# A change to a kernel

A Trainium2 kernel in Tile for eight cores. Each change is traced through the code before it is run; then its result is given, and at the end why.

## The inputs

From the reference program:

~~~python
D_MODEL = 1024
BATCH = 1
SEQ = 1024
DEPTH = 1
D_MIX = D_MODEL
ROPE_THETA = 500000.0
Q_BLOCK = 128
NSA_HEADS = 8
NSA_KV_GROUPS = 2
NSA_HPG = NSA_HEADS // NSA_KV_GROUPS
NSA_HEAD_DIM = 64
NSA_ROPE_DIM = NSA_HEAD_DIM // 4
CMP_BLOCK = 32
CMP_STRIDE = 16
CMP_HIDDEN = 4 * NSA_HEAD_DIM
SLC_BLOCK = 64
SLC_TOPK = 16
WINDOW = 512
FORCE_SCORE = 1e9
MLA_HEADS = 8
MLA_NOPE_DIM = 64
MLA_ROPE_DIM = 32
MLA_V_DIM = 64
MLA_Q_RANK = 384
MLA_KV_RANK = 256
D_FF = 2816
ALPHA = (2.0 * DEPTH) ** 0.25
BETA = (8.0 * DEPTH) ** -0.25
N_MOD = 9
EPS = 1e-5
NSA_Q = NSA_HEADS * NSA_HEAD_DIM
NSA_KV = NSA_KV_GROUPS * NSA_HEAD_DIM
NSA_GATE = 3 * NSA_HEADS
IN_SIZES = [NSA_Q] + [NSA_KV] * 6 + [NSA_GATE, MLA_Q_RANK, MLA_KV_RANK, MLA_ROPE_DIM]
D_IN = sum(IN_SIZES)
kernel_name = "hymba_nsa_mla_macaron_deepnorm_adaln"
~~~

The reference program's inputs, by name, type and shape, before any split over the cores:

~~~text
x: bfloat16 [1, 1024, 1024]
c: bfloat16 [1, 1024]
w_ada: bfloat16 [1, 1024, 9216]
b_ada: bfloat16 [1, 9216]
ln_g: bfloat16 [1, 3, 1024]
ln_b: bfloat16 [1, 3, 1024]
ffn1_wg: bfloat16 [1, 1024, 2816]
ffn1_wu: bfloat16 [1, 1024, 2816]
ffn1_wd: bfloat16 [1, 2816, 1024]
w_in: bfloat16 [1, 1024, 1976]
cmp_k_pos: bfloat16 [1, 32, 64]
cmp_k_w1: bfloat16 [1, 2048, 256]
cmp_k_w2: bfloat16 [1, 256, 64]
cmp_v_pos: bfloat16 [1, 32, 64]
cmp_v_w1: bfloat16 [1, 2048, 256]
cmp_v_w2: bfloat16 [1, 256, 64]
mla_q_norm: bfloat16 [1, 384]
mla_kv_norm: bfloat16 [1, 256]
mla_w_uq: bfloat16 [1, 384, 768]
mla_w_ukv: bfloat16 [1, 256, 1024]
w_out: bfloat16 [1, 1024, 1024]
ffn2_wg: bfloat16 [1, 1024, 2816]
ffn2_wu: bfloat16 [1, 1024, 2816]
ffn2_wd: bfloat16 [1, 2816, 1024]
~~~

## The kernel

This version passes the check below. Parts that the changes do not touch are left out, as marked.

~~~python
import contextlib
import ml_dtypes
import numpy as np
import concourse.bass as bass
from concourse import mybir
from concourse.replica_groups import get_cc_xor_peer_info
AX = ("core_a", "core_b", "hbm")
BF, F16, F32 = mybir.dt.bfloat16, mybir.dt.float16, mybir.dt.float32
AF, OP = mybir.ActivationFunctionType, mybir.AluOpType
AXX = mybir.AxisListType.X
ALPHA = 2.0 ** 0.25
EPS = 1e-5
NEG = -1e30
G8 = [list(range(8))]
def input_shard_spec():
    return {"x": (None, ("core_a", "core_b"), None), "c": (None, AX), "w_ada": (None, AX, None), "ffn1_wg": (None, None, "hbm"), "ffn1_wu": (None, None, "hbm"),
            "ffn1_wd": (None, "hbm", None)}
def tables():
    pos = np.arange(1024, dtype=np.float32)[:, None]
    def cs(half):
        inv = (np.float32(500000.0) ** (-np.arange(half, dtype=np.float32) / np.float32(half))).astype(np.float32)
        ang = pos * inv[None, :]
        return np.cos(ang).astype(np.float32), np.sin(ang).astype(np.float32)
    c8, s8 = cs(8)
    c16, s16 = cs(16)
    rope = np.concatenate([c8, c8, -s8, s8, c16, c16, -s16, s16], 1).astype(np.float32)
    return rope, np.eye(128).astype(ml_dtypes.bfloat16), np.eye(128, dtype=np.float16)
def kernel(tc, ins, outs):
    nc = tc.nc
    PE, ACT, DVE, POOL, SP = nc.tensor, nc.scalar, nc.vector, nc.gpsimd, nc.sync
# ... lines 31 to 33 left out
    idb_d = nc.inline_tensor(idb_np, name="idb_d")
    idf_d = nc.inline_tensor(idf_np, name="idf_d")
    pid = nc.sync.partition_id()
    es = contextlib.ExitStack()
    with es:
        P = es.enter_context(tc.sbuf_pool(name="P", bufs=1))
        TMP = es.enter_context(tc.sbuf_pool(name="TMP", bufs=2))
        def bc(ap, axis, n):
            s = list(ap.shape)
            s.insert(axis, n)
            return ap.unsqueeze(axis).to_broadcast(s)
        def allgather(dst, src, pat):
            with tc.collective(replica_groups=G8, shared_outs=[dst], sems=1) as cc:
                (s,) = cc.sems
                inc = cc.remote_dma_broadcast_einops(dst, src, remote_sem=s, repeat=pat)
                trig = cc.last_trigger
                cc.wait_inc(s, inc, acquire=[dst])
            return trig
        def alltoall(*pairs):
            with tc.collective(replica_groups=G8, shared_outs=[d for d, _ in pairs], sems=1) as cc:
                (s,) = cc.sems
                inc = sum(cc.remote_dma_broadcast_einops(d, x, remote_sem=s, rearrange="R p S f -> S p R f") for d, x in pairs)
                trig = cc.last_trigger
                cc.wait_inc(s, inc, acquire=[d for d, _ in pairs])
            return trig
        def pair_exchange(dst, src):
            with tc.collective(replica_groups=G8, shared_outs=[dst], sems=1, alternate_barrier_sems=True) as cc:
                (s,) = cc.sems
                n = None
                for arm in tc.SwitchCoreId([mybir.EngineType.Pool]):
                    peer = get_cc_xor_peer_info(arm.logical, 1, node_id_4=arm.node_id_4)
                    cc.remote_dma(dst, src, remote_sem=s, pid=peer.peer_pid, routing_id=peer.peer_routing_id, dma_engine_mask=peer.peer_dma_mask)
                    cnt = bin(peer.peer_dma_mask).count("1")
                    assert n in (None, cnt)
                    n = cnt
                cc.wait_inc(s, n, acquire=[dst])
        def sync_after(ins, after):
            tc.add_manual_dep(ins.ins, after.ins.name, mybir.DependencyInfo(mybir.DependencyClass.Sync, mybir.DependencyReason.DATA), reason="bulk load behind exchange")
        chain = [None]
        def load(out, in_, after=None):
            if chain[0] is None:
                r = SP.dma_start(out=out, in_=in_)
            else:
                with tc.issue_after(chain[0].ins):
                    r = SP.dma_start(out=out, in_=in_)
            chain[0] = r
            if after is not None:
                sync_after(r, after)
            return r
        def gather_rank0(dst, src, parts):
            aps = [dst[:, 1:8, a:b] for a, b in parts]
            with tc.collective(replica_groups=G8, shared_outs=[dst], sems=len(parts), alternate_barrier_sems=True) as cc:
                for arm in tc.SwitchCoreId([mybir.EngineType.Pool]):
                    me = arm.logical % 8
                    total = 0
                    for r in range(1, 8):
                        base = arm.logical - me
                        back = get_cc_xor_peer_info(base + r, r, node_id_4=arm.node_id_4)
                        total += bin(back.peer_dma_mask).count("1")
                        if r == me:
# ... lines 94 to 101 left out
        def warm(ps, tag, bufs, n, w, after=None):
            t = ps.tile([128, 512], F32, name="warm", tag=tag, bufs=bufs)
            with tc.issue_after(after.ins) if after is not None else contextlib.nullcontext():
                for _ in range(n):
                    PE.matmul(t[:, 0:w], ones[:, 0:128], (ones if w == 128 else wsrc)[:, 0:w], start=True, stop=True)
        def preload(after, name):
            with tc.issue_after(after.ins):
                ACT.preload_act_table_set(name)
        idf = P.tile([128, 128], F16, name="idf")
        cbf = P.tile([128, 640 + 512], BF, name="cbf")
        cmt = P.tile([128, 1024], BF, name="cmt")
        rp = P.tile([128, 96], F32, name="rp")
        cin = P.tile([128, 1], BF, name="cin")
        csl = P.tile([128, 1], BF, name="csl")
        ctmp = P.tile([128, 1], F32, name="ctmp")
        rows = P.tile([128, 128], BF, name="rows")
        rows2 = P.tile([64, 128], BF, name="rows2")
        posr = P.tile([32, 128], BF, name="posr")
        cst = P.tile([128, 128], F32, name="cst")
        posT = P.tile([128, 32], BF, name="posT")
        ones = P.tile([128, 128], BF, name="ones")
        wsrc = P.tile([128, 512], BF, name="wsrc")
        idb = cbf[:, 0:128]
        mq, mqt, wq, wqt = (cbf[:, 128 * i:128 * (i + 1)] for i in range(1, 5))
        cmq = cbf[:, 640:1152].rearrange("p (i n) -> p i n", n=64)
        pa = tc.psum_pool(name="pa", bufs=1)
        ps = pa.__enter__()
        W = tc.sbuf_pool(name="W", bufs=1, reuse_waits="tile")
        WP = W.__enter__()
        sq1, sks, skw = (WP.tile([128, 8, 128], F16, name=n) for n in ("sq1", "sks", "skw"))
        sv1 = WP.tile([128, 8, 132], F16, name="sv1")
        sq2, sk2 = (WP.tile([128, 8, 128], F16, name=n) for n in ("sq2", "sk2"))
        sv2 = WP.tile([128, 8, 66], F16, name="sv2")
        wuq = WP.tile([128, 3, 768], BF, name="wuq")
        wukv = WP.tile([128, 2, 1024], BF, name="wukv")
        win = WP.tile([128, 8, 1976], BF, name="win")
        Fp = tc.sbuf_pool(name="F", bufs=1, side="right")
        F = Fp.__enter__()
        wad = F.tile([128, 9216], BF, name="wad")
        xown = ins["x"][0, bass.ds((pid % 2) * 128, 128), :]
        load(cin[:], ins["c"][0, :].unsqueeze(1))
        ACT.preload_act_table_set("exp_and_others")
        ACT.dma_start(out=wad[:, 0:2048], in_=ins["w_ada"][0, :, 0:2048])
        ACT.dma_start(out=idb, in_=idb_d[:, :])
        ACT.dma_start(out=rows[0:72, :], in_=ins["b_ada"][0].rearrange("(j p) -> j p", p=128))
        DVE.memset(ones[:], 2.0 ** -10)
        POOL.memset(wsrc[:], 2.0 ** -10)
        mod = P.tile([128, 72], F32, name="mod")
        der = P.tile([128, 14, 8], F32, name="der")
        xa = P.tile([128, 8, 128], F32, name="xa")
        uT = P.tile([128, 8, 128], F16, name="uT")
        zt = P.tile([128, 8, 128], F16, name="zt")
        zz = P.tile([128, 8, 128], BF, name="zz")
        w2 = P.tile([128, 2, 2, 64], BF, name="w2")
# ... lines 156 to 159 left out
        lb = [cst[:, 96 + 8 * i:104 + 8 * i] for i in range(3)]
        wi = ins["w_in"][0].rearrange("(k p) f -> p k f", p=128)
        def ring_tile(pool, n):
            return pool.tile([128, 8, 256], BF, name="rt", tag="ring", bufs=n)
        lth = [None]
        def ffn(gs, us, ds, ps, hT, side, gus, crow, rst, rs):
            for f in range(11):
                if f < len(gus):
                    gu = AP_.tile([128, 2, 2, 128], F32, name="gub", bufs=2)
                    for q in range(4):
                        lmm = PE.matmul(gus[f][:, q // 2, q % 2], crow[f][:, 128 * q:128 * q + 128], rst[:], start=False, stop=q == 3)
                    DVE.tensor_tensor(gu[:], gus[f], bc(bc(rs[:], 1, 2), 1, 2), OP.mult)
                else:
                    gu = ps.tile([128, 2, 2, 128], F32, name="gu", tag="gu", bufs=2)
                    for wi_, ws in ((0, gs), (1, us)):
                        for m in range(2):
                            for k in range(8):
                                lmm = PE.matmul(gu[:, wi_, m], ws[f][:, k, 128 * m:128 * m + 128], uT[:, k], start=k == 0, stop=k == 7)
                th = TMP.tile([128, 2, 128], F32, name="th")
                lt = ACT.activation(th[:], gu[:, 0], AF.Tanh, scale=0.5)
                tg = TMP.tile([128, 2, 128], F32, name="tg")
                DVE.scalar_tensor_tensor(tg[:], th[:], 1.0, gu[:, 0], OP.add, OP.mult)
                DVE.tensor_tensor(hT[:, 2 * f:2 * f + 2], tg[:], gu[:, 1], OP.mult)
                if f in side:
                    side[f](lmm, lt)
                if f == 5:
                    lth[0] = lt
            preload(lt, "natural_log_exp_and_others")
        def ln(emit, gate, ps, nwarm=0, pre=None, mid=None, rst=None):
            s = ps.tile([128, 2, 128], F32, name="s", tag="t", bufs=2)
            def stats(k):
                for q, src in ((0, zt), (1, zz)):
                    for kk in (k - 1, k):
                        lm = PE.matmul(s[:, q], ones[:], src[:, kk], start=q == 0 and kk == 0, stop=q == 1 and kk == 7)
                return lm
            for k in range(8):
                y = emit(k)
                DVE.scalar_tensor_tensor(zt[:, k], y, gate[:, k:k + 1], xa[:, k], OP.mult, OP.add)
                if pre:
                    pre(k)
                if k % 2:
                    ACT.activation(zz[:, k - 1:k + 1], zt[:, k - 1:k + 1], AF.Square)
                    if k > 1:
                        stats(k - 2)
            if mid:
                mid(0, None)
            lm = stats(7)
            if mid:
                mid(1, lm)
            if nwarm:
                warm(ps, "t", 2, nwarm, 512, lm)
            msq = TMP.tile([128, 128], F32, name="msq")
            mu = TMP.tile([128, 128], F16, name="mu")
            rs = TMP.tile([128, 128], F16, name="rs")
            ACT.activation(msq[:], s[:, 0], AF.Square)
            ACT.copy(mu[:], s[:, 0])
            DVE.scalar_tensor_tensor(msq[:], s[:, 1], EPS, msq[:], OP.add, OP.subtract)
            ACT.activation(msq[:], msq[:], AF.Ln)
            le = ACT.activation(rs[:], msq[:], AF.Exp, scale=-0.5)
            if rst is not None:
                ACT.activation(rst[32:33], msq[32:33], AF.Exp, scale=0.5)
                ACT.mul(rst[0:1], s[0:1, 0], -1.0)
            DVE.tensor_tensor(zt[:], zt[:], bc(mu[:], 1, 8), OP.subtract)
            for h in range(2):
                DVE.tensor_tensor(zt[:, 4 * h:4 * h + 4], zt[:, 4 * h:4 * h + 4], bc(rs[:], 1, 4), OP.mult)
            return le, rs
        x2 = F.tile([128, 2, 1024], BF, name="x2")
        wd1 = F.tile([128, 11, 1024], BF, name="wd1")
        uF = F.tile([128, 8, 2, 128], F16, name="uF")
        hF = F.tile([128, 11, 2, 128], F16, name="hF")
        ysp = F.tile([128, 8, 128], F16, name="ysp")
        yrp = F.tile([128, 8, 128], F16, name="yrp")
        wgv = ins["ffn1_wg"][0].rearrange("(k p) f -> p k f", p=128)
        wuv = ins["ffn1_wu"][0].rearrange("(k p) f -> p k f", p=128)
        load(x2[:, 0], xown)
        load(x2[:, 1], ins["x"][0, bass.ds(((pid + 1) % 2) * 128, 128), :])
        g1s, u1s = [], []
        def load_gu(f, after=None, kinds=(0, 1)):
            w = 256 if f < 4 else 384
            for lst, v, tg in [((g1s, wgv, "g1"), (u1s, wuv, "u1"))[q] for q in kinds]:
                t = F.tile([128, 8, w], BF, name="w1t", tag=tg if f < 4 else tg + "b", bufs=4 if f < 4 else 1)
                load(t[:], v[:, :, 256 * f:256 * f + w], after)
                lst.append(t)
        load_gu(0, kinds=(0,))
        c1 = ACT.activation(ctmp[:], cin[:], AF.Tanh, scale=0.5)
        with tc.issue_after(c1.ins):
            ACT.dma_start(out=idf[:], in_=idf_d[:, :])
            ACT.dma_start(out=rows2[0:24, :], in_=ins["ln_g"][0].rearrange("l (k p) -> (l k) p", p=128))
            ACT.dma_start(out=rows2[24:48, :], in_=ins["ln_b"][0].rearrange("l (k p) -> (l k) p", p=128))
            ACT.dma_start(out=rows2[48:51, :], in_=ins["mla_q_norm"][0].rearrange("(k p) -> k p", p=128))
            ACT.dma_start(out=rows2[51:53, :], in_=ins["mla_kv_norm"][0].rearrange("(k p) -> k p", p=128))
        DVE.tensor_scalar(ctmp[:], ctmp[:], 0.5, 0.5, OP.mult, OP.add)
        DVE.tensor_tensor(csl[:], ctmp[:], cin[:], OP.mult)
        warm(ps, "t", 2, 36, 128)
        msent = []
        def mod_part(part, a, b, after=None):
            pm = ps.tile([128, 72], F32, name="pm", tag="t", bufs=2)
            for j in range(a, b):
                with tc.issue_after(after.ins) if after is not None else contextlib.nullcontext():
                    PE.matmul(pm[:, j:j + 1], wad[:, 128 * j:128 * j + 128], csl[:], start=True, stop=True)
            msend = P.tile([128, b - a], F32, name="msend%d" % part)
            mrecv = P.tile([128, 8, b - a], F32, name="mrecv%d" % part)
            msent.append(DVE.tensor_copy(msend[:], pm[:, a:b]))
            if part == 0:
                tr = ps.tile([128, 128], BF, name="tr", tag="gu", bufs=2)
                PE.transpose(tr[:, 0:72], rows[0:72, :], idb[0:72, 0:72])
                DVE.tensor_copy(cst[:, 0:72], tr[:, 0:72])
            trig = allgather(mrecv[:], msend[:], "R p f -> S p R f")
            DVE.tensor_reduce(mod[:, a:b], mrecv[:].rearrange("p r f -> p f r"), AXX, OP.add)
            DVE.tensor_tensor(mod[:, a:b], mod[:, a:b], cst[:, a:b], OP.add)
            return trig
        t0 = mod_part(0, 0, 16)
        POOL.memset(cbf[:, 128:1152], 0.0)
        POOL.memset(cmt[:], 0.0)
        for ap, pat, cm, base, op in ((mq, [[-1, 128]], 1, 0, OP.is_ge), (mqt, [[1, 128]], -1, 0, OP.is_ge), (wq, [[1, 128]], -1, 0, OP.is_gt),
                                      (wqt, [[-1, 128]], 1, 0, OP.is_gt), (cmq, [[128, 8], [-16, 64]], 1, -31, OP.is_ge), (cmt[:], [[1, 1024]], -16, -31, OP.is_ge)):
            POOL.affine_select(ap, ap, pat, op, NEG, base=base, channel_multiplier=cm)
        DVE.tensor_scalar(der[:, 0], sc[0], 1.0, None, OP.add)
        xps = []
        for kh in range(2):
            xp = ps.tile([128, 4, 2, 128], BF, name="xp", tag="t", bufs=2)
            for k in range(4):
                for t in range(2):
                    c0 = 512 * kh + 128 * k
                    lx = PE.transpose(xp[:, k, t], x2[:, t, c0:c0 + 128], idb)
            ACT.mul(xa[:, 4 * kh:4 * kh + 4], xp[:, :, 0], ALPHA)
            xps.append(xp)
        warm(ps, "gu", 2, 5, 512, lx)
        for k in range(8):
            xk = xps[k // 4][:, k % 4]
            if k // 4:
                DVE.tensor_scalar(uF[:, k], xk, der[:, 0, k:k + 1], sh[0][:, k:k + 1], OP.mult, OP.add)
            else:
                ACT.activation(uF[:, k], xk, AF.Identity, scale=der[:, 0, k:k + 1], bias=sh[0][:, k:k + 1])
        load_gu(0, msent[0], kinds=(1,))
        load_gu(1)
        for f in range(2, 5):
            load_gu(f)
        wdv = ins["ffn1_wd"][0].rearrange("(t p) f -> p t f", p=128)
        for a, b in ((0, 3), (3, 6)):
            load(wd1[:, a:b], wdv[:, a:b])
        for a, b in ((2048, 4400), (4400, 6800), (6800, 9216)):
            load(wad[:, a:b], ins["w_ada"][0, :, a:b])
        for a, b in ((6, 9), (9, 11)):
            load(wd1[:, a:b], wdv[:, a:b])
        for f in range(11):
            gu = ps.tile([128, 2, 2, 128], F32, name="gu1", tag="gu", bufs=2)
            for wi_, ws in ((0, g1s), (1, u1s)):
                for n, k in enumerate((4, 0, 5, 1, 6, 2, 7, 3)):
                    PE.matmul(gu[:, wi_], ws[min(f // 2, 4)][:, k, 128 * (f - 2 * min(f // 2, 4)):128 * (f - 2 * min(f // 2, 4)) + 128], uF[:, k], start=n == 0, stop=n == 7)
            th = TMP.tile([128, 2, 128], F32, name="th")
            lt = ACT.activation(th[:], gu[:, 0], AF.Tanh, scale=0.5)
            tg = TMP.tile([128, 2, 128], F32, name="tg")
            DVE.scalar_tensor_tensor(tg[:], th[:], 1.0, gu[:, 0], OP.add, OP.mult)
            DVE.tensor_tensor(hF[:, f], tg[:], gu[:, 1], OP.mult)
            if f == 4:
                tr = ps.tile([128, 64], BF, name="trc", tag="t", bufs=2)
                PE.transpose(tr[:, 0:53], rows2[0:53, :], idb[0:53, 0:53])
                DVE.tensor_copy(cst[:, 72:125], tr[:, 0:53])
        preload(lt, "natural_log_exp_and_others")
        POOL.memset(sq1[64:128], 0.0)
        POOL.memset(sks[64:128], 0.0)
        POOL.memset(skw[64:128], 0.0)
        POOL.memset(sks[64:65], 1.0)
        POOL.memset(skw[96:97], 1.0)
        POOL.memset(sv1[:, :, 64:66], 1.0)
        POOL.memset(sv1[:, :, 130:132], 1.0)
        POOL.memset(sq2[96:128], 0.0)
# ... lines 328 to 330 left out
        def post_ln(l, xo):
            a2, b2, ag, ab = (der[:, 4 + 4 * l + i] for i in range(4))
            for k in range(8):
                if k % 3 == 0:
                    la = ACT.activation(uT[:, k], zt[:, k], AF.Identity, scale=a2[:, k:k + 1], bias=b2[:, k:k + 1])
                else:
                    DVE.tensor_scalar(uT[:, k], zt[:, k], a2[:, k:k + 1], b2[:, k:k + 1], OP.mult, OP.add)
            for k in range(8):
                POOL.tensor_scalar(xo[:, k], zt[:, k], ag[:, k:k + 1], ab[:, k:k + 1], OP.mult, OP.add)
            return la
        def ybank():
            return ps.tile([128, 4, 128], F32, name="yd", tag="y", bufs=4)
        yp = [ybank(), ybank()]
        for t in range(11):
            for k in range(8):
                lp = PE.matmul(yp[k // 4][:, k % 4], wd1[:, t, 128 * k:128 * k + 128], hF[:, t, 1], start=t == 0 and k % 4 == 0, stop=t == 10 and k % 4 == 3)
            if t == 5:
                t1m = mod_part(1, 16, 72, lp)
# ... lines 349 to 361 left out
        pair_exchange(yrp[:], ysp[:])
        load(rp[:], rope_d[bass.ds(pid * 128, 128), :])
        load(posr[:, 0:64], ins["cmp_k_pos"][0])
        load(posr[:, 64:128], ins["cmp_v_pos"][0])
        wl = [(a, b, k) for a, b in ((1280, 1976), (0, 640), (640, 1280)) for k in (0, 4)]
        for n, (a, b, k) in enumerate(wl):
            if n == 4:
                load(wuq[:], ins["mla_w_uq"][0].rearrange("(k p) f -> p k f", p=128))
                load(wukv[:], ins["mla_w_ukv"][0].rearrange("(k p) f -> p k f", p=128))
            load(win[:, k:k + 4, a:b], wi[:, k:k + 4, a:b], (None, t1m)[n] if n < 2 else yl)
        y = [ybank(), ybank()]
        for k in range(8):
            for t in range(11):
                PE.matmul(y[k // 4][:, k % 4], wd1[:, t, 128 * k:128 * k + 128], hF[:, t, 0], start=t == 0 and k % 4 == 0, stop=False)
            if k in (6, 7):
                b = k - 6
                PE.matmul(y[b][:], idf[:], yrp[:, 4 * b:4 * b + 4], start=False, stop=True)
        def emit1(k):
            return y[k // 4][:, k % 4]
        tr2 = ps.tile([128, 128], BF, name="tr2", tag="gu", bufs=2)
        PE.transpose(tr2[:, 0:32], posr[:], idb[0:32, 0:32])
        ACT.copy(posT[:], tr2[:, 0:32])
        ln(emit1, der[:, 1], ps, 9)
# ... lines 385 to 388 left out
        FW = FWp.__enter__()
        hT = FW.tile([128, 22, 128], F16, name="hT")
        rq1, rks, rkw, rq2, rk2 = (FW.tile([128, 8, 128], F16, name=n) for n in ("rq1", "rks", "rkw", "rq2", "rk2"))
        rv1 = FW.tile([128, 8, 132], F16, name="rv1")
        rv2 = FW.tile([128, 8, 66], F16, name="rv2")
        send3 = FW.tile([128, 8, 68], F16, name="send3")
        recv3 = FW.tile([128, 8, 68], F16, name="recv3")
        kab = FW.tile([128, 2, 2, 128], F16, name="kab")
        gsg = FW.tile([128, 24], F32, name="gsg")
        sendo = FW.tile([128, 8, 128], F16, name="sendo")
        recvo = FW.tile([128, 8, 128], F16, name="recvo")
        NR = 20
        w1q = [ring_tile(FW, NR) for _ in range(4)]
        for q in range(4):
            for kind, nm in ((0, "k"), (1, "v")):
                load(w1q[q][64 * kind:64 * kind + 64], ins["cmp_%s_w1" % nm][0].rearrange("(l d) f -> d l f", d=64)[:, 8 * q:8 * q + 8, :])
        for kind, nm in ((0, "k"), (1, "v")):
            load(w2[:, kind], ins["cmp_%s_w2" % nm][0].rearrange("(m p) f -> p m f", p=128))
        fwg = ins["ffn2_wg"][0].rearrange("(k p) f -> p k f", p=128)
        fwu = ins["ffn2_wu"][0].rearrange("(k p) f -> p k f", p=128)
        fwd = ins["ffn2_wd"][0].rearrange("(t p) f -> p t f", p=128)
        gs, us, ds = [], [], []
        def load_f2(f, after=None, half=None, pool=None):
            for v, lst in {None: ((fwg, gs), (fwu, us)), True: ((fwg, gs),), False: ((fwu, us),)}[half]:
                t = pool.tile([128, 8, 256], BF, name="rt2", tag="ring", bufs=2) if pool is not None else ring_tile(FW, NR)
                load(t[:], v[:, :, 256 * f:256 * f + 256], after)
                lst.append(t)
        pb = tc.psum_pool(name="pb", bufs=1, reuse_waits="tile")
        ps = pb.__enter__()
        def bank(i, dt=F32):
            return ps.tile([128, 512], F32, name="bk", tag="b%d" % i, bufs=1) if dt == F32 else ps.tile([128, 8, 128], F16, name="bt", tag="b%d" % i, bufs=1)
        hA, hB, hC, hE, hD, tca, tcb = bank(0), bank(1), bank(2), bank(3), bank(4), bank(5, F16), bank(6, F16)
        def hmm(dst, a, b, ks=range(8)):
            for k in ks:
                PE.matmul(dst[:, 0:b - a], uT[:, k], win[:, k, a:b], start=k == 0, stop=k == 7)
# ... lines 424 to 426 left out
        ssq = WP.tile([128, 2], F32, name="ssq")
        scr = WP.tile([128, 384], F32, name="scr")
        cqn = WP.tile([128, 640], F16, name="cqn")
# ... lines 430 to 437 left out
        cqT = WP.tile([128, 5, 128], F16, name="cqT")
        for k in range(3):
            PE.transpose(tca[:, k], cqn[:, 128 * k:128 * k + 128], idf[:])
        for k in range(2):
            PE.transpose(tcb[:, k], cqn[:, 384 + 128 * k:512 + 128 * k], idf[:])
        for k in range(3):
            DVE.tensor_scalar(cqT[:, k], tca[:, k], cst[:, 120 + k:121 + k], None, OP.mult)
# ... lines 445 to 447 left out
        qm = WP.tile([128, 8, 96], F16, name="qm")
        km = WP.tile([128, 8, 96], F16, name="km")
        mra = WP.tile([128, 9, 32], F32, name="mra")
        mrb = WP.tile([128, 9, 32], F32, name="mrb")
# ... lines 452 to 481 left out
        for h in range(8):
            PE.transpose(t1[0:96, h], qm[:, h], idf[:])
        DVE.tensor_scalar(sq2[0:96], t1[0:96], 96.0 ** -0.5, None, OP.mult)
        t2 = bank(7, F16)
        for h in range(8):
            PE.transpose(t2[0:96, h], km[:, h], idf[:])
        ACT.copy(sk2[0:96], t2[0:96])
        ex = tc.collective(replica_groups=G8, shared_outs=[t[:] for t in (rv2, rq2, rk2, rv1, rq1, rks, rkw, recv3)], sems=3)
        cc = ex.__enter__()
        def scatter(n, *pairs):
            inc = sum(cc.remote_dma_broadcast_einops(d, x, remote_sem=cc.sems[n], rearrange="R p S f -> S p R f") for d, x in pairs)
            return cc.last_trigger, lambda: cc.wait_inc(cc.sems[n], inc, acquire=[d for d, _ in pairs])
        _, wait2 = scatter(0, (rv2[:], sv2[:]), (rq2[:], sq2[:]), (rk2[:], sk2[:]))
        hs = WP.tile([128, 20, 64], F16, name="hs")
        vA, vB = (t[:].rearrange("p (b d) -> p b d", d=64) for t in (hA, hB))
        vC = hC[:, 0:256].rearrange("p (b d) -> p b d", d=64)
        ra = WP.tile([128, 18, 16], F32, name="ra")
        rb = WP.tile([128, 18, 16], F32, name="rb")
        def nrope(v, b0, n):
            b = slice(b0, b0 + n)
            DVE.tensor_tensor(ra[:, b], v[:, 0:n, 0:16], bc(rp[:, 0:16], 1, n), OP.mult)
            DVE.tensor_tensor(rb[:, b, 0:8], v[:, 0:n, 8:16], bc(rp[:, 16:24], 1, n), OP.mult)
            DVE.tensor_tensor(rb[:, b, 8:16], v[:, 0:n, 0:8], bc(rp[:, 24:32], 1, n), OP.mult)
# ... lines 505 to 515 left out
        for h in range(8):
            PE.transpose(tq[h // 4][0:64, h % 4], hs[:, h], idf[:])
        for g in range(2):
            PE.transpose(tks[0:64, g], hs[:, 12 + g], idf[:])
        for g in range(2):
            PE.transpose(tkw[0:64, g], hs[:, 16 + g], idf[:])
        for g in range(2):
            PE.transpose(tkc[0:64, g], hs[:, 8 + g], idf[:])
            ltk = PE.transpose(tkc[64:128, g], hs[:, 10 + g], idf[:])
        ACT.mul(sq1[0:64, 0:4], tq[0][0:64, 0:4], 0.125)
        DVE.tensor_scalar(sq1[0:64, 4:8], tq[1][0:64, 0:4], 0.125, None, OP.mult)
# ... lines 527 to 542 left out
        def sbank():
            return ps.tile([128, 512], F32, name="sb", tag="s", bufs=3)
        def xtile():
            return ps.tile([128, 512], F32, name="eb", tag="e", bufs=3)
        A = tc.sbuf_pool(name="A", bufs=1, reuse_waits="tile")
        AP_ = A.__enter__()
        wout = AP_.tile([128, 8, 1024], BF, name="wout")
        FW2p = tc.sbuf_pool(name="FW2", bufs=1, reuse_waits="tile")
        FW2 = FW2p.__enter__()
        def bulk(trig):
            load_f2(0, trig)
            load_f2(1)
            for hf in range(2):
                load(wout[64 * hf:64 * hf + 64], ins["w_out"][0, 512 * hf:512 * hf + 512, :].rearrange("(r p) f -> p r f", p=64))
            for f in range(2, 6):
                load_f2(f)
        zp = AP_.tile([128, 8, 128], F16, name="zp")
        ab2 = AP_.tile([128, 8, 2], F16, name="ab2")
        cpad = [AP_.tile([128, 4, 33], F16, name="cpad%d" % f) for f in range(2)]
        rst = AP_.tile([33, 128], F16, name="rst")
        crow = [AP_.tile([33, 512], F16, name="crow%d" % f) for f in range(2)]
        rqw = AP_.tile([128, 8, 128], F16, name="rqw")
        kcm = AP_.tile([128, 128], F16, name="kcm")
        vcm = AP_.tile([128, 66], F16, name="vcm")
        abk = []
        def ab_piece(m, a):
            if not abk:
                for kind in range(2):
                    abk.append(ps.tile([128, 64], F32, name="abk", tag="o", bufs=2))
            for l in range(16):
                for kind in range(2):
                    rr = slice(64 * kind, 64 * kind + 64)
                    lq = 16 * a + l
                    o = 16 * (2 * m + a)
                    with tc.issue_after(lt[0].ins):
                        lt[0] = PE.matmul(abk[kind][:, o:o + 16].rearrange("p (g i) -> p g i", g=2), w1q[lq // 8][rr, lq % 8, 128 * m:128 * m + 128], kab[rr, a, :, l:l + 113:16], start=l == 0, stop=l == 15)
        def ab_send():
# ... lines 580 to 584 left out
            g3 = send3[:, :, 64:68]
            with tc.issue_after(lw.ins):
                ACT.activation(gsg[:], gsg[:], AF.Tanh, scale=0.5)
            POOL.tensor_scalar(g3[:, :, 0:3], gsg[:].rearrange("p (h b) -> p h b", b=3), 0.5, 0.5, OP.mult, OP.add)
# ... lines 589 to 592 left out
            bulk(trig3)
            with tc.issue_after(trig3.ins):
                POOL.memset(rqw[64:128], 0.0)
                POOL.memset(kcm[:], 0.0)
# ... lines 597 to 604 left out
                    POOL.memset(cpad[f][:], 0.0)
                POOL.tensor_copy(ab2[:, :, 0], der[:, 8])
                POOL.tensor_copy(ab2[:, :, 1], der[:, 9])
        def compress_a():
            xb = AP_.tile([128, 4, 8, 8], F32, name="xb")
            g1 = AP_.tile([128, 4, 64], F32, name="g1")
            gl = AP_.tile([128, 4, 64], F16, name="gl")
            v = recv3[:, :, 0:64].rearrange("p r (q a i) -> p q r a i", q=4, a=2)
            POOL.memset(xb[:, :, 7, 7:8], 0.0)
            for q in range(4):
                POOL.tensor_tensor(xb[:, q, :, 0:7], v[:, q, :, 0, 0:7], v[:, q, :, 1, 1:8], OP.add)
            POOL.tensor_tensor(xb[:, :, 0:7, 7], v[:, :, 0:7, 0, 7], v[:, :, 1:8, 1, 0], OP.add)
            x = xb[:].rearrange("p q r i -> p q (r i)")
            POOL.tensor_tensor(g1[:], x, x, OP.mult)
            POOL.tensor_scalar(g1[:], g1[:], 0.044715, 1.0, OP.mult, OP.add)
            POOL.tensor_tensor(g1[:], g1[:], x, OP.mult)
            ACT.activation(g1[:], g1[:], AF.Tanh, scale=0.7978845608028654)
            DVE.scalar_tensor_tensor(gl[:], g1[:], 1.0, x, OP.add, OP.mult)
            return gl
        def compress_b(gl):
            kp = xtile()
            for m in range(2):
                PE.matmul(kp[0:64, 0:63], w2[:, 0, m], gl[:, m, 0:63], start=m == 0, stop=m == 1)
            ACT.mul(kcm[0:64, 0:63], kp[0:64, 0:63], 0.5)
            vp = xtile()
            for m in range(2):
                PE.matmul(vp[0:63, 0:64], gl[:, 2 + m, 0:63], w2[:, 1, m], start=m == 0, stop=m == 1)
            ACT.mul(vcm[0:63, 0:64], vp[0:63, 0:64], 0.5)
        POOL.memset(send3[:, :, 67:68], 0.0)
        o16 = AP_.tile([128, 8, 128], F16, name="o16")
        mx = AP_.tile([128, 4, 2, 8], F32, name="mx")
        ngm = AP_.tile([128, 8, 4], F16, name="ngm")
        def smax(rq, rk, slot, w, i, c):
            j0 = max(0, i - w + 1)
            edge = w < 8 and i >= w - 1
            a = j0 + 4 * c
            s = sbank()
            b = min(i + 1, a + 4)
            n = 128 * (b - a)
            has_d, has_e = b == i + 1, edge and a == j0
            PE.matmul(s[:, 0:n], rq[:, i], rk[:, a:b], start=True, stop=not (has_d or has_e))
            if has_e:
                PE.matmul(s[:, 0:128], idb, wq, start=False, stop=not has_d)
            if has_d:
                PE.matmul(s[:, n - 128:n], idb, mq, start=False, stop=True)
            DVE.tensor_reduce(mx[:, slot, c, i:i + 1], s[:, 0:n], AXX, OP.max)
        def cmp_max(h):
            s = sbank()
            PE.matmul(s[:, 0:256], idb, cbf[:, 640 + 256 * h:896 + 256 * h], start=True, stop=False)
            for i in range(4):
                PE.matmul(s[:, 64 * i:64 * i + 64], rqw[:, 4 * h + i], kcm[:, 0:64], start=False, stop=i == 3)
            DVE.tensor_reduce(mx[:, 3, 0, 4 * h:4 * h + 4], s[:, 0:256].rearrange("p (i n) -> p i n", n=64)[:, :, 0:63], AXX, OP.max)
        def write_m(rq, row, b0, nb, h):
            i4 = slice(4 * h, 4 * h + 4)
            if h:
                DVE.tensor_tensor(mx[:, b0, 0, 4:8], mx[:, b0, 0, 4:8], mx[:, b0, 1, 4:8], OP.max)
            DVE.tensor_scalar(ngm[:, i4, b0:b0 + nb].rearrange("p i b -> p b i"), mx[:, b0:b0 + nb, 0, i4], -1.0, 60000.0, OP.mult, OP.min)
            pm = xtile()
            for i in range(4):
                PE.matmul(pm[row:row + nb, 128 * i:128 * i + 128], ngm[:, 4 * h + i, b0:b0 + nb], idf[:], start=True, stop=True)
            ACT.copy(rq[row:row + nb, i4], pm[row:row + nb, 0:512].rearrange("p (i t) -> p i t", t=128))
        def max_list(rq, rk, slot, w, row, nb, h, extra=None):
            L = []
            for i in range(4 * h + 3, 4 * h - 1, -1):
                for c in range(2 if h else 1):
                    L.append(lambda i=i, c=c: smax(rq, rk, slot, w, i, c))
            if extra:
                L.append(lambda: extra(h))
            L.append(lambda: write_m(rq, row, slot, nb, h))
            return L
        def exp_chunk(rq, rk, w, h, j, pts):
            a, b = max(j, 4 * h), min(j + w, 4 * h + 4)
            if a >= b:
                return
            has_d, has_e = a == j, w < 8 and b == j + w
            s = xtile()
            n = 128 * (b - a)
            PE.matmul(s[:, 0:n], rk[:, j], rq[:, a:b], start=True, stop=not (has_d or has_e))
            if has_d:
                PE.matmul(s[:, 0:128], idb, mqt, start=False, stop=not has_e)
            if has_e:
                PE.matmul(s[:, n - 128:n], idb, wqt, start=False, stop=True)
            pt = AP_.tile([128, 512 if j <= 4 * h else 128 * (4 * h + 4 - j)], F16, name="pt", tag="pt%d_%d" % (h, j), bufs=2)
            la[0] = ACT.activation(pt[:, 0:n], s[:, 0:n], AF.Exp)
            pts[h, j] = (pt, a)
        def pv(pts, rv, vo, w, h, fin):
            o = ps.tile([128, 4, 65], F32, name="ob", tag="o", bufs=2)
            for i in range(4 * h, 4 * h + 4):
                js = range(max(0, i - w + 1), i + 1)
                for j in js:
                    pt, a = pts[h, j]
                    PE.matmul(o[:, i % 4], pt[:, 128 * (i - a):128 * (i - a) + 128], rv[:, j, vo:vo + 65], start=j == js[0], stop=j == i)
            fin(o, h)
        def exp_list(rq, rk, rv, vo, w, fin, h):
            pts = {}
            L = []
            for j in range(max(0, 4 * h - w + 1), 4 * h + 4):
                L.append(lambda j=j: exp_chunk(rq, rk, w, h, j, pts))
            L.append(lambda: pv(pts, rv, vo, w, h, fin))
            return L
        def finish(dst, gate):
            def f(o, h):
                i4 = slice(4 * h, 4 * h + 4)
                r = AP_.tile([128, 4], F32, name="rr", bufs=3)
                if gate == 0:
                    DVE.tensor_scalar(r[:], o[:, :, 64], 1e-30, None, OP.max)
                    DVE.reciprocal(r[:], r[:])
                else:
                    DVE.reciprocal(r[:], o[:, :, 64])
                if gate is not None:
                    DVE.tensor_tensor(r[:], r[:], recv3[:, i4, 64 + gate], OP.mult)
                DVE.tensor_tensor(dst[:, i4], o[:, :, 0:64], bc(r[:], 2, 64), OP.mult)
            return f
        os_ = [AP_.tile([128, 8, 64], F32, name="os%d" % b) for b in range(3)]
        la = [None]
        def cmp_out(h):
            s = xtile()
            PE.matmul(s[:], kcm[:], rqw[:, 4 * h:4 * h + 4], start=True, stop=False)
            PE.matmul(s[:], idb, cmt[:, 512 * h:512 * h + 512], start=False, stop=True)
            ptc = AP_.tile([128, 512], F16, name="ptc", bufs=2)
            la[0] = ACT.activation(ptc[:], s[:], AF.Exp)
            o = ps.tile([128, 4, 65], F32, name="ob", tag="o", bufs=2)
            for i in range(4):
                lt[0] = PE.matmul(o[:, i], ptc[:, 128 * i:128 * i + 128], vcm[:, 0:65], start=True, stop=True)
            if h == 0:
                lt[0] = rows_mm(1, rows_mm(0, lt[0]))
            i4 = slice(4 * h, 4 * h + 4)
            POOL.tensor_tensor(os_[0][:, i4], os_[0][:, i4], os_[1][:, i4], OP.add)
            finish(os_[2], 0)(o, h)
            DVE.tensor_tensor(o16[:, i4, 0:64], os_[0][:, i4], os_[2][:, i4], OP.add)
            to = ps.tile([128, 4, 128], F16, name="to", tag="o", bufs=2)
            for i in range(4):
                with tc.issue_after(lt[0].ins):
                    lt[0] = PE.transpose(to[:, i], o16[:, 4 * h + i], idf[:])
            (ACT.copy if h else DVE.tensor_copy)(sendo[:, i4], to[:])
        lt = [None]
        M = lambda h: max_list(rq2, rk2, 0, 8, 96, 1, h)
        S = lambda h: max_list(rq1, rks, 1, 8, 64, 1, h)
        Wn = lambda h: max_list(rqw, rkw, 2, 5, 96, 2, h, cmp_max)
        eM = lambda h: exp_list(rq2, rk2, rv2, 0, 8, finish(o16[:, :, 64:128], None), h)
        eS = lambda h: exp_list(rq1, rks, rv1, 0, 8, finish(os_[0], 1), h)
        eW = lambda h: exp_list(rqw, rkw, rv1, 66, 5, finish(os_[1], 2), h)
        maxs = M(1) + M(0) + S(1) + Wn(1) + S(0) + Wn(0)
        exps = eM(1) + eM(0) + eS(1) + eW(1) + [lambda: cmp_out(1)] + eS(0) + eW(0) + [lambda: cmp_out(0)]
        abl = [lambda m=m, a=a: ab_piece(m, a) for m in range(2) for a in range(2)] + [ab_send]
        gl = []
        t = xtile()
        with tc.issue_after(ltk.ins):
            for _ in range(5):
                lt[0] = PE.matmul(t[:], ones[:], wsrc[:], start=True, stop=True)
        for f in abl[:4]:
            f()
        side = {2: abl[4]}
        side[18] = lambda: gl.append(compress_a())
        side[28] = lambda: compress_b(gl[0])
        def rows_mm(f, after):
            cr = sbank()
            with tc.issue_after(after.ins):
                for q in range(4):
                    for k in range(8):
                        r = PE.matmul(cr[:, 2 * q:2 * q + 2], (us if q // 2 else gs)[f][:, k, 128 * (q % 2):128 * (q % 2) + 128], ab2[:, k], start=k == 0, stop=k == 7)
            ACT.copy(cpad[f][:, :, 0:33:32], cr[:, 0:8].rearrange("p (q c) -> p q c", c=2))
            return r
        def rows_t(f):
            t = ps.tile([33, 4, 128], F16, name="ct", tag="s", bufs=3)
            for q in range(4):
                r = PE.transpose(t[:, q], cpad[f][:, q], idf[:])
            ACT.copy(crow[f][:].rearrange("p (q t) -> p q t", q=4), t[:])
            return r
        LAG = 12
# ... lines 775 to 782 left out
        trigo = alltoall((recvo[:], sendo[:]))
        with tc.issue_after(lt[0].ins):
            rows_t(0)
            lt[0] = rows_t(1)
# ... lines 787 to 795 left out
        for t in range(11):
            d = ring_tile(FW, NR)
            load(d[:].rearrange("p a b -> p (a b)").rearrange("p (t f) -> p t f", t=2), fwd[:, 2 * t:2 * t + 2, :])
            ds.append(d)
        def quarter():
            return ps.tile([128, 512], F32, name="y", tag="y", bufs=4)
        ys = []
        def emit2(k):
            if k % 2 == 0:
                y = quarter()
                ys.append(y)
                for kk in (k, k + 1):
                    for r in range(8):
                        PE.matmul(y[:, 128 * (kk - k):128 * (kk - k) + 128], wout[:, r, 128 * kk:128 * kk + 128], recvo[:, r], start=r == 0, stop=r == 7)
            return ys[k // 2][:, 128 * (k % 2):128 * (k % 2) + 128]
        gus = []
        def begin(f, ks, after=None):
            with tc.issue_after(after.ins) if after is not None else contextlib.nullcontext():
                for k in ks:
                    for q in range(4):
                        r = PE.matmul(gus[f][:, q // 2, q % 2], (us if q // 2 else gs)[f][:, k, 128 * (q % 2):128 * (q % 2) + 128], zp[:, k], start=k == 0 and q == 0, stop=False)
            return r
        def mid(n, lm):
            if n == 0:
                for _ in range(2):
                    gus.append(quarter()[:].rearrange("p (a b t) -> p a b t", a=2, b=2))
                begin(0, range(5))
            else:
                begin(1, range(8), begin(0, range(5, 8), lm))
        def pre(k):
            if k < 6:
                ACT.activation(zp[:, k], zt[:, k], AF.Copy, scale=der[:, 8, k:k + 1])
            else:
                DVE.tensor_scalar(zp[:, k], zt[:, k], der[:, 8, k:k + 1], None, OP.mult)
        _, rs2 = ln(emit2, der[:, 2], ps, 0, pre, mid, rst)
        xh = FW.tile([128, 8, 128], F16, name="xh")
        preload(post_ln(1, xh), "exp_and_others")
        xt = FW.tile([128, 1024], F16, name="xt")
        gr = FW.tile([128, 1024], F16, name="gr")
        dg = FW.tile([128, 8, 128], F16, name="dg")
        def side_x(pe, act):
            tx = ps.tile([128, 8, 128], F16, name="tx", tag="t", bufs=2)
            with tc.issue_after(pe.ins):
                for k in range(8):
                    PE.transpose(tx[:, k], xh[:, k], idf[:])
            ACT.copy(xt[:].rearrange("p (k f) -> p k f", k=8), tx[:])
        def side_g(pe, act):
            for k in range(8):
                POOL.tensor_scalar(dg[:, k], idf[:], der[:, 3, k:k + 1], None, OP.mult)
            for n in range(2):
                q = quarter()
                with tc.issue_after(pe.ins):
                    PE.matmul(q[:], ones[:], dg[:, 4 * n:4 * n + 4], start=True, stop=True)
                ACT.mul(gr[:, 512 * n:512 * n + 512], q[:], 1024.0)
        ffn(gs, us, ds, ps, hT, {2: side_x, 4: side_g}, gus, crow, rst, rs2)
        FW2p.__exit__(None, None, None)
        A.__exit__(None, None, None)
        L = tc.sbuf_pool(name="L", bufs=1, reuse_waits="tile")
        LP = L.__enter__()
        xall = LP.tile([128, 8, 1024], BF, name="xall")
        lgr = LP.tile([128, 1024], BF, name="lgr")
        lbr = LP.tile([128, 1024], BF, name="lbr")
        with tc.issue_after(lth[0].ins):
            POOL.memset(xall[:], 0.0)
        load(lgr[:], ins["ln_g"][0, 2:3, :].to_broadcast([128, 1024]))
        load(lbr[:], ins["ln_b"][0, 2:3, :].to_broadcast([128, 1024]))
        xs = LP.tile([128, 1024], BF, name="xs")
        z = LP.tile([128, 1024], F32, name="z")
        sq = LP.tile([128, 1024], BF, name="sq")
        H = (slice(0, 512), slice(512, 1024))
        st = LP.tile([128, 2, 3], F32, name="st")
        sv = LP.tile([128, 4], F32, name="sv")
        epsc = LP.tile([128, 1], F32, name="epsc")
# ... lines 869 to 881 left out
        def center(E, a, b):
            return E.scalar_tensor_tensor(z[:, a:b], z[:, a:b], mu, lgr[:, a:b], OP.subtract, OP.mult)
        def scale(E, a, b):
            return E.scalar_tensor_tensor(xs[:, a:b], z[:, a:b], var, lbr[:, a:b], OP.mult, OP.add)
# ... lines 886 to 889 left out
        ACT.activation(var, var, AF.Exp, scale=-0.5)
        with tc.issue_after(lv.ins):
            center(DVE, 256, 1024)
        CH = ((0, 320), (320, 640), (640, 1024))
# ... lines 894 to 905 left out
~~~

## The check

Each version is built for the chip and then run in the instruction-level simulator with its race detector on. The run must end, and the outputs must be finite and agree with the reference within bounds. A version can fail by a data race, a semaphore race, a deadlock, NaN or inf, wrong values, a read of memory that it has not written, or a refusal by the build. The simulator fills memory that was never written with NaN and refuses most reads of bytes that still belong to an earlier tile. Tile gives a tile its slot at its first write; tiles of one tag take their slots in the order in which the code first writes them, while other ready work may be reordered; a deadlock over slots is found when the kernel is built. The race detector takes semaphore waits and drains, with what follows from them, as order. Queue order serves between TensorE's matmuls and transposes, except in the row-tile case below; on another engine it does not order a compute instruction's write after an earlier compute instruction's read, whatever the distance. It also counts as data races, when nothing orders them, two engines on one PSUM bank and 32-partition quadrant, reads included; two matmuls from different row tiles of one tiling mode into one bank and quadrant; and two Pool instructions in which different Q7 cores both read or both write the same 16 partitions, the cores being counted from each operand's start partition. A wait on an engine's compute instruction covers its earlier compute instructions. Most reads of SBUF or PSUM bytes last written under another tensor's name are refused, padding included.

## Change 1, to the kernel above

~~~diff
--- before.py
+++ after.py
@@ -234,20 +234,20 @@
         load(x2[:, 0], xown)
         load(x2[:, 1], ins["x"][0, bass.ds(((pid + 1) % 2) * 128, 128), :])
         g1s, u1s = [], []
+        small = [(idf[:], idf_d[:, :]), (rows2[0:24, :], ins["ln_g"][0].rearrange("l (k p) -> (l k) p", p=128)),
+                 (rows2[24:48, :], ins["ln_b"][0].rearrange("l (k p) -> (l k) p", p=128)),
+                 (rows2[48:51, :], ins["mla_q_norm"][0].rearrange("(k p) -> k p", p=128)),
+                 (rows2[51:53, :], ins["mla_kv_norm"][0].rearrange("(k p) -> k p", p=128))]
         def load_gu(f, after=None, kinds=(0, 1)):
             w = 256 if f < 4 else 384
             for lst, v, tg in [((g1s, wgv, "g1"), (u1s, wuv, "u1"))[q] for q in kinds]:
                 t = F.tile([128, 8, w], BF, name="w1t", tag=tg if f < 4 else tg + "b", bufs=4 if f < 4 else 1)
                 load(t[:], v[:, :, 256 * f:256 * f + w], after)
                 lst.append(t)
+                if f and small:
+                    load(*small.pop(0))
         load_gu(0, kinds=(0,))
         c1 = ACT.activation(ctmp[:], cin[:], AF.Tanh, scale=0.5)
-        with tc.issue_after(c1.ins):
-            ACT.dma_start(out=idf[:], in_=idf_d[:, :])
-            ACT.dma_start(out=rows2[0:24, :], in_=ins["ln_g"][0].rearrange("l (k p) -> (l k) p", p=128))
-            ACT.dma_start(out=rows2[24:48, :], in_=ins["ln_b"][0].rearrange("l (k p) -> (l k) p", p=128))
-            ACT.dma_start(out=rows2[48:51, :], in_=ins["mla_q_norm"][0].rearrange("(k p) -> k p", p=128))
-            ACT.dma_start(out=rows2[51:53, :], in_=ins["mla_kv_norm"][0].rearrange("(k p) -> k p", p=128))
         DVE.tensor_scalar(ctmp[:], ctmp[:], 0.5, 0.5, OP.mult, OP.add)
         DVE.tensor_tensor(csl[:], ctmp[:], cin[:], OP.mult)
         warm(ps, "t", 2, 36, 128)
@@ -679,13 +679,13 @@
             has_d, has_e = a == j, w < 8 and b == j + w
             s = xtile()
             n = 128 * (b - a)
-            PE.matmul(s[:, 0:n], rk[:, j], rq[:, a:b], start=True, stop=not (has_d or has_e))
-            if has_d:
-                PE.matmul(s[:, 0:128], idb, mqt, start=False, stop=not has_e)
-            if has_e:
-                PE.matmul(s[:, n - 128:n], idb, wqt, start=False, stop=True)
+            PE.matmul(s[:, 0:n], rk[:, j], rq[:, a:b], start=True, stop=True)
             pt = AP_.tile([128, 512 if j <= 4 * h else 128 * (4 * h + 4 - j)], F16, name="pt", tag="pt%d_%d" % (h, j), bufs=2)
             la[0] = ACT.activation(pt[:, 0:n], s[:, 0:n], AF.Exp)
+            if has_d:
+                POOL.affine_select(pt[:, 0:128], pt[:, 0:128], [[1, 128]], OP.is_ge, 0.0, base=0, channel_multiplier=-1)
+            if has_e:
+                POOL.affine_select(pt[:, n - 128:n], pt[:, n - 128:n], [[-1, 128]], OP.is_gt, 0.0, base=0, channel_multiplier=1)
             pts[h, j] = (pt, a)
         def pv(pts, rv, vo, w, h, fin):
             o = ps.tile([128, 4, 65], F32, name="ob", tag="o", bufs=2)
~~~

### Trace

1. The hunks, in order.
 - Hunk 1a adds a Python list `small` of five (destination, source) pairs: `idf`, and `rows2` rows 0:24, 24:48, 48:51, 51:53. `load_gu` pops one pair per weight tile when `f` is nonzero, issued by `load` on SP.
 - Hunk 1b removes the five ACT loads behind `c1`.
 - Hunk 2a removes the two mask matmuls from `exp_chunk` (operands `idb`, `mqt`, `wqt`, PSUM tag `e`) and sets `stop=True` on the score matmul.
 - Hunk 2b adds up to two `POOL.affine_select` calls, in place on `pt` (F16, SBUF, tags `pt%d_%d`), after the Exp.

2. Are all five small loads issued? `load_gu(0, kinds=(0,))` has `f` = 0 and pops nothing. `load_gu(0, msent[0], kinds=(1,))` also has `f` = 0. `load_gu(1)` runs two kinds and pops `idf` and rows 0:24. `load_gu(2)` pops 24:48 and 48:51. `load_gu(3)` pops 51:53 after its first tile; after its second the list is empty. `load_gu(4)` pops nothing. All five are therefore issued, and 24+24+3+2 = 53 rows are covered, which is exactly what `rows2[0:53, :]` reads.

3. Does any reader come before the moved writes in program order? Between the old place and `load_gu(1)` the code runs `warm` (`ones`, `wsrc`), `mod_part(0, ...)` (`wad`, `csl`, `rows`, `idb`), the Pool masks, the `xp` transposes (with `idb`) and the `uF` writes. None names `idf` or `rows2`. The first printed read of `rows2` is the `trc` transpose at `f == 4`, after every `load_gu` call. The first printed read of `idf` is `PE.matmul(y[b][:], idf[:], ...)` after `pair_exchange`. Both follow their writes under the same tile name, so dependency tracking puts a wait on the DMA. Lines 349 to 361 are left out, but they also come after the loads in program order.

4. Could the SP chain close a cycle? Each load gets an ordering edge from the previous one. The `u1` load of `f` = 0 waits for `msent[0]`, a DVE copy that depends on `wad[:, 0:2048]`, loaded on ACT, and on `csl`. Neither depends on a small load. Tags `g1` and `u1` have 4 slots for `f` = 0..3, and `g1b`/`u1b` have one slot for `f` = 4, so no weight load waits for the FFN loop to release anything. The FFN loop at `f == 4` waits for rows that SP delivers without needing PE's FFN loop. There is no cycle. A transfer issued on SP uses the same hardware descriptor path as one from ACT; the Trainium skill gives plain copies to either. The dtypes match as before, so no cast is added.

5. Does the removal of the ACT block strip a wait? `issue_after(c1.ins)` only placed the transfers in ACT's queue; `c1` still computes `ctmp` for the DVE ops that follow. Readers of `idf` and `rows2` get their waits from the tile accesses.

6. Is the score accumulation still well formed? `PE.matmul(s[:, 0:n], rk[:, j], rq[:, a:b], start=True, stop=True)` starts and ends the group in one matmul. With `h` = 1, `j` = 0, `w` = 8: `a` = 4, `b` = 8, `n` = 512 fp32, one bank. With `j` = 7: `a` = 7, `b` = 8, `n` = 128. The Exp reads the written columns 0:n only. The `e` bank keeps its earlier users, PE and ACT; Pool never touches it, which matters because Pool cannot access PSUM.

7. Are the selected halves right? The stationary operand is `rk[:, j]`, so partition p is the key and column i the query. Old `mqt` was `[[1, 128]]`, multiplier -1, `is_ge`: keep where i - p >= 0. The new diagonal select has the same expression, with fill 0 instead of -1e30. Old `wqt` was `[[-1, 128]]`, multiplier 1, `is_gt`: keep where p - i > 0; the new edge select matches. Exp of a score with -1e30 added is 0, so the fills agree.

8. Are the column blocks right? For `w` = 5, `h` = 1, `j` = 0: `a` = 4, `b` = min(5, 8) = 5, `n` = 128, `has_e` true, `has_d` false; columns 0:128 are query block 4, keys 0, distance 512, the window edge. For `j` = 3: `a` = 4, `b` = 8, `has_e` true, `n` = 512, and columns 384:512 are block 7. For `j` = 4: `a` = 4 = `j`, `b` = 8, `has_d` true, `has_e` false as `j + w` = 9; columns 0:128 are block 4, the diagonal. Both flags together would need five blocks in a half of four, so never. In the `w` = 8 lists `has_e` is off.

9. Can the unmasked Exp do harm? The row stored in `rq` is minus the maximum over allowed keys, since `smax` still adds `mq` and `wq`. A forbidden key can exceed that maximum, so its Exp can exceed 1. F16 overflows near exp(11.1). Query 0 is the worst case: its maximum is its single own score. Scores are scaled by 0.125 or 96^-0.5 from normalised activations, which suggests differences of a few units, though the weight draw is not printed. Should one element overflow, the select replaces it by 0.0 rather than multiplying it, and `pv` reads only after. A residue of doubt stays here: an inf that a check might notice on the way.

10. Who orders Exp, select and `pv`? The chain is ACT write of `pt`, Pool read and write of it, then PE read as `pt[:, 128 * (i - a):...]`. All go through one tile, so Tile generates ACT to Pool and Pool to PE semaphores. `pts[h, j]` is consumed in `pv`, placed after every chunk of that half. Tag `pt%d_%d` has two slots; the third branch's Exp waits for the release of the first branch's tile, which now includes the Pool access. The first branch's `pv` does not depend on the third, so no slot cycle arises.

11. Is the new instruction legal, and do Q7 cores clash? `pt` is SBUF, starts at partition 0, and spans 128 partitions, so each core works on its own 16 partitions, in place. The call has the positional form already used for the masks, in F16 instead of BF. The Trainium skill does not say anything about affine selection by name. A diagonal select covers one 128-column block, and no two selects touch the same `pt` block.

12. Could Pool's queue jam? Pool also carries the collectives and `compress_a`. Exps come behind maxima with `LAG = 12`; the interleaving itself is left out, as are parts of `ab_send`. In trace order `ab_send` precedes the early exps. A select waits only for its Exp, which waits for PE; if Pool is busy with a receive, the peers' sends of that exchange do not need this core's select. ACT's Tanh in `compress_a` needs Pool work traced before it, and later selects follow in the same order. No printed line closes a loop. The last selects precede `alltoall((recvo[:], sendo[:]))`, whose source depends on them on every core alike.

13. Weighing: the small loads are complete and ahead of their readers, the masks match in orientation and columns, and Tile orders the new Pool access. The riskiest new access is the in-place select on an Exp that may be large; `POOL.affine_select(..., 0.0, ...)` closes it by replacing the element before `pv` reads it. The forecast is a pass, with overflow on the way and unseen Pool scheduling as the remaining risks.

Verdict before the run: it passes the check (chance of passing: 84 in 100).

### Result

The version produced NaN or inf.

~~~text
concourse.bass_interp.WorkerFailure: Worker process crashed during simulation: 2 (exit code 1), 3 (exit code 1), 4 (exit code 1), 5 (exit code 1), 7 (exit code 1), 8 (exit code 1)
Worker 2 raised bass_rust.NonfiniteError: pt_1955 has 8 nonfinite elements, 0.048828125%
(The other workers' errors are in this exception's `raised`, and on stderr.)
~~~

## Trying a fix

Step 9 names it: the unmasked Exp overflows F16. The message's 8 elements at 0.048828125% make 128 by 128 elements of `pt`, such as one masked block of 128 columns or a tile of only the diagonal block (`j` = 4h + 3). The select comes too late; masked blocks, edge ones too, need bounded scores before Exp.

~~~diff
--- before.py
+++ after.py
@@ -681,4 +681,6 @@
             n = 128 * (b - a)
             PE.matmul(s[:, 0:n], rk[:, j], rq[:, a:b], start=True, stop=True)
+            for c in [0] * has_d + [n - 128] * has_e:
+                DVE.tensor_scalar(s[:, c:c + 128], s[:, c:c + 128], 10.0, None, OP.min)
             pt = AP_.tile([128, 512 if j <= 4 * h else 128 * (4 * h + 4 - j)], F16, name="pt", tag="pt%d_%d" % (h, j), bufs=2)
             la[0] = ACT.activation(pt[:, 0:n], s[:, 0:n], AF.Exp)
~~~

Exp(10) is about 22026, inside F16, and Pool still replaces forbidden elements by 0.0. Allowed scores have their maximum subtracted, so they stay near or below zero and the clamp leaves them alone. DVE may read and write fp32 PSUM, and Tile orders PE, DVE and ACT through `s`. The remaining risks are scheduling with the added DVE work, and a Pool or numerical fault that the first stop hid. Chance of passing: 87 in 100.

The patched version passed the check.

The pass bears out that unbounded scores in the masked blocks made the Exp overflow F16; the patched version was not run on a chip. The clamp cures the overflow, keeps Pool's masking and puts a DVE step before Exp. No other printed Exp lost its mask. "a tile of only the diagonal block" is not settled: the edge chunk `h` = 1, `j` = 0, `w` = 5 also writes 128 columns.

## Why change 1 failed

The check lists NaN or inf among the failures, and the run shows that this covers an intermediate tile. Before the change the mask matmuls added -1e30 ahead of the Exp, so forbidden elements became 0, although the subtracted maximum covers allowed keys only.

On a chip no harm is shown: by the code's order the inf would be overwritten with 0.0 before `pv` reads it, and only the checker objects.

The trace in hindsight. Step 9 reached the mechanism and let it go. Its "a few units" was assumed: the printed code gives no limit on the difference between a forbidden score and the allowed maximum. Its "Query 0 is the worst case" was no bound either: any query's forbidden score may exceed its allowed maximum by more than 11.09.

Step 13 then used `POOL.affine_select(..., 0.0, ...)` as the closing line. It protects the reader `pv`, not `pt` between Exp and select. Step 9 had named exactly this ("an inf that a check might notice on the way") without following it.

Step 7's "so the fills agree" holds for the values after the select only. The recounts in steps 2 and 8 stand. The patched version keeps the selects and passes with the scores of the masked blocks capped at 10.0, so the order of Exp and select was not itself the fault once the Exp was bounded.

To carry over. When a mask moves from before an Exp to after it, check whether the subtracted maximum still covers every element that reaches the Exp unmasked and, if it does not, whether the output dtype, here F16, can hold the largest Exp; a later select does not undo an inf that the check sees before the select has replaced it.
